# A change to a kernel

A Trainium2 kernel in Tile. Each change is traced through the code before it is run; then its result is given, and at the end why.

## The inputs

From the reference program:

~~~python
D_MODEL = 2048
BATCH = 1
SEQ = 256
DEPTH = 2
N_A = DEPTH // 2
N_B = DEPTH - N_A
MIX_W = D_MODEL
MEM_HEADS = 4
MEM_HEAD_DIM = 128
MEM_W = MEM_HEADS * MEM_HEAD_DIM
CHUNK = 128
G_HEADS = 12
G_DIM = 128
G_W = G_HEADS * G_DIM
MLA_HEADS = 12
NOPE_DIM = 128
ROPE_DIM = 64
V_DIM = 128
Q_RANK = 512
KV_RANK = 512
Q_BLOCK = 128
ROPE_THETA = 10000.0
D_FF = 5632
CONV_W = 3
EPS = 1e-6
kernel_name = "yoco_gmlp_mla_memxattn_convffn"
_drawn_inputs = setup_inputs
def setup_inputs(seed: int = 0) -> dict:
    key = jax.random.key(seed)
    ks = jax.random.split(key, 26)
    def nrm(k, shape, scale):
        return jax.random.normal(k, shape, jnp.float32) * scale
    def gain(k, shape):
        return 1.0 + 0.05 * jax.random.normal(k, shape, jnp.float32)
    D = D_MODEL
    return {
        "x": nrm(ks[0], (BATCH, SEQ, D), 1.0),
        "mem": nrm(ks[1], (BATCH, 256, D), 1.0),
        "positions": (jnp.arange(SEQ, dtype=jnp.int32)[None, :]
                      + jax.random.randint(ks[2], (BATCH, 1), 0, 1024, dtype=jnp.int32)),
        "g_mix": gain(ks[3], (DEPTH, D)),
        "g_ffn": gain(ks[4], (DEPTH, D)),
        "g_final": gain(ks[5], (D,)),
        "w_in_a": nrm(ks[6], (N_A, D, 2 * G_W + MEM_W), D ** -0.5),
        "g_v": gain(ks[7], (N_A, G_W)),
        "w_sp": nrm(ks[8], (N_A, G_HEADS, CHUNK, CHUNK), CHUNK ** -0.5),
        "b_sp": 1.0 + 0.1 * jax.random.normal(ks[9], (N_A, G_HEADS, CHUNK), jnp.float32),
        "g_kv": gain(ks[10], (D,)),
        "w_kv_a": nrm(ks[11], (D, KV_RANK + ROPE_DIM), D ** -0.5),
        "g_kv_lat": gain(ks[12], (KV_RANK,)),
        "w_in_b": nrm(ks[13], (N_B, D, Q_RANK + MEM_W), D ** -0.5),
        "g_q_lat": gain(ks[14], (N_B, Q_RANK)),
        "w_uq": nrm(ks[15], (N_B, Q_RANK, MLA_HEADS * (NOPE_DIM + ROPE_DIM)), Q_RANK ** -0.5),
        "w_uk": nrm(ks[16], (N_B, KV_RANK, MLA_HEADS, NOPE_DIM), KV_RANK ** -0.5),
        "w_uv": nrm(ks[17], (N_B, KV_RANK, MLA_HEADS, V_DIM), KV_RANK ** -0.5),
        "g_mem": gain(ks[18], (DEPTH, D)),
        "w_mem_kv": nrm(ks[19], (DEPTH, D, 2 * MEM_W), D ** -0.5),
        "w_out": nrm(ks[20], (DEPTH, MIX_W, D), MIX_W ** -0.5),
        "w_ffn_up": nrm(ks[21], (DEPTH, D, 2 * D_FF), D ** -0.5),
        "conv_w": nrm(ks[22], (DEPTH, CONV_W, 2 * D_FF), CONV_W ** -0.5),
        "conv_b": nrm(ks[23], (DEPTH, 2 * D_FF), 0.01),
        "w_ffn_down": nrm(ks[24], (DEPTH, D_FF, D), D_FF ** -0.5),
    }
def setup_inputs(seed=0):
    import zlib
    import numpy as np
    out = dict(_drawn_inputs(seed))
    spreads = {}
    factors = {'g_v': 3.061,
     'g_kv': 5.241,
     'g_kv_lat': 5.228,
     'g_q_lat': 8.0,
     'g_mem': 8.0,
     'conv_b': 6.249}
    for name, (base, spread) in spreads.items():
        noise = np.random.default_rng([zlib.crc32(name.encode()), seed]).standard_normal(out[name].shape)
        drawn = base * np.exp(spread * noise) if base else spread * noise
        out[name] = __import__('jax').numpy.asarray(drawn.astype(out[name].dtype))
    for name, factor in factors.items():
        out[name] = (out[name] * factor).astype(out[name].dtype)
    return out
~~~

## The kernel

This version passes the check below. Parts that the changes do not touch are left out, as marked.

~~~python
import math
from contextlib import ExitStack, nullcontext
import concourse.bass as bass
import concourse.tile as tile
from concourse import mybir
from concourse.masks import make_identity
F32 = mybir.dt.float32
F32R = mybir.dt.float32r
I32 = mybir.dt.int32
BF16 = mybir.dt.bfloat16
AF = mybir.ActivationFunctionType
ALU = mybir.AluOpType
AX = mybir.AxisListType
P = 128
D = 2048
S = 256
NB = D // P
GH = 12
GW = GH * 128
MH = 4
MW = 512
FF = 5632
FB = FF // P
QR = 512
KR = 512
ROPE = 64
HALF = ROPE // 2
THETA = 10000.0
EPS = 1e-6
# ... lines 30 to 37 stand in the diff
    for _ in range(count):
        e = math.floor(math.log2(rest)) if rest > 0 else 0
        q = 2.0 ** (e - bits + 1)
        p = math.floor(rest / q) * q
        pieces.append(p)
        rest -= p
        if rest <= 0:
            break
    return pieces
def two_pi_pieces(scale, bits, count):
    from fractions import Fraction
    digits = Fraction(
        "6.283185307179586476925286766559005768394338798750211641949889184615632812572417997256069650684234136"
    ) * Fraction(scale)
    out = []
    rest = digits
    for _ in range(count):
        e = 0
        while Fraction(2) ** (e + 1) <= rest:
            e += 1
        while Fraction(2) ** e > rest:
            e -= 1
        q = Fraction(2) ** (e - bits + 1)
        p = (rest // q) * q
        out.append(float(p))
        rest -= p
    return out
class Kernel:
    def __init__(self, ctx, tc, t, out):
        self.tc, self.nc, self.t, self.out = tc, tc.nc, t, out
        self.ctx = ctx
        self.n = 0
        pool = lambda name, bufs=1, **k: ctx.enter_context(tc.tile_pool(name=name, bufs=bufs, **k))
        self.cp = pool("cp")
        self.wp = pool("wp")
        self.ap = pool("ap")
        self.ps = pool("ps", 8, space=bass.MemoryType.PSUM)
    def uid(self, s):
        self.n += 1
        return f"{s}_{self.n}"
    def psum(self, dt=F32):
        return self.ps.tile([P, 512], dt, tag="ps", name=self.uid("ps"))
    def tmp(self, pool, shape, tag, bufs=2, dt=F32):
        return pool.tile(shape, dt, tag=tag, name=self.uid(tag), bufs=bufs)
    def split_tile(self, tag, moves=False):
        w = self.wp.tile([P, 1088], F32R, tag=tag, name=self.uid(tag), bufs=4 if tag == "whi" else 5)
        return w[:, :1024] if moves else w[:, 19 : 19 + 1024]
    def chunk(self, src, nk, ncol, gains=None, heads=None, moves=False):
        nc, n = self.nc, nk * ncol
        raw = self.wp.tile([P, 1024], F32, tag="raw", name=self.uid("raw"), bufs=4)
        hi, lo = self.split_tile("whi", moves), self.split_tile("wlo", moves)
        view = lambda x: x[:, :n].rearrange("p (k c) -> p k c", k=nk)
        self.last_raw = nc.sync.dma_start(out=view(raw), in_=src).ins.name
        if heads is not None:
            s = view(raw).rearrange("p k (h c) -> p k h c", h=2)
            for c0, c1 in ((0, heads), (heads, ncol // 2)):
                o = lambda x: view(x)[:, :, 2 * c0 : 2 * c1].rearrange("p k (h c) -> p k h c", h=2)
                nc.scalar.activation(o(hi), s[:, :, :, c0:c1], AF.Copy)
                nc.vector.tensor_tensor(o(lo), s[:, :, :, c0:c1], o(hi).bitcast(F32), ALU.subtract)
            return view(hi), view(lo)
        if gains is None:
            nc.scalar.activation(hi[:, :n], raw[:, :n], AF.Copy)
            nc.vector.tensor_tensor(lo[:, :n], raw[:, :n], hi[:, :n].bitcast(F32), ALU.subtract)
        else:
            for k in range(nk):
                s = slice(k * ncol, (k + 1) * ncol)
                nc.scalar.activation(hi[:, s], raw[:, s], AF.Copy, scale=gains[k])
                nc.vector.scalar_tensor_tensor(
                    lo[:, s], raw[:, s], gains[k], hi[:, s].bitcast(F32), ALU.mult, ALU.subtract
                )
        return view(hi), view(lo)
    def stacked(self, src, nk, ncol, gains):
        nc, n = self.nc, nk * ncol
        raw, full = (self.wp.tile([P, 1024], F32, tag="raw", name=self.uid("raw"), bufs=4) for _ in range(2))
        nc.sync.dma_start(out=raw[:, :n].rearrange("p (k c) -> p k c", k=nk), in_=src)
        v3 = lambda x: x[:, :n].rearrange("p (k c) -> p k c", k=nk)
        g3 = gains.rearrange("p (k a) -> p k a", a=1).to_broadcast([P, nk, ncol])
        nc.vector.tensor_tensor(v3(full), v3(raw), g3, ALU.mult)
        blocks = []
        for i, tag in enumerate(("whi", "wlo")):
            w = self.split_tile(tag)
            half = slice(i * nk // 2, (i + 1) * nk // 2)
# ... lines 120 to 122 left out
            blocks += [w[:, j * P : (j + 1) * P] for j in range(nk // 2)]
        return blocks
# ... lines 125 to 134 left out
    def gemm_fm(self, src, kbs, nblk, rhs, evict, nk=2, gain=None, hooks={}):
        accs = [self.psum() for _ in range(nblk)]
        chunks = list(range(0, len(kbs), nk))
        def split(c):
            g = None if gain is None else [gain(kbs[c + i]) for i in range(nk)]
            hi, lo = self.chunk(src(kbs[c], nk), nk, nblk * P, g)
            jobs = []
            for b in range(nblk):
                cols = slice(b * P, (b + 1) * P)
# ... lines 144 to 147 left out
        for n, c in enumerate(chunks):
            self.mm_fm(split(c))
            for f in hooks.get(n, ()):
# ... lines 151 to 159 left out
    def gemm_tm(self, src, nkb, ncol, lhs, evict, nk=2, gain=None, hooks={}, late=0):
        accs = [self.psum() for _ in range(2)]
        nch = nkb // nk
        order = lambda *engines: self.tc.manual_schedule(engines=set(engines)) if late else nullcontext()
        ET = mybir.EngineType
        def half(c, tb, hi, lo, cols=slice(0, ncol)):
# ... lines 166 to 168 left out
        kept = []
        with order(ET.PE):
            for c in range(nch):
                g = None if gain is None else [gain(c * nk + i) for i in range(nk)]
# ... lines 173 to 176 left out
                else:
                    kept.append((c, hi, lo))
                for f in hooks.get(c, ()):
                    f()
            with order(ET.DVE, ET.Activation):
                if late:
                    evict(0, accs[0])
                for c, hi, lo in kept[:-1]:
                    half(c, 1, hi, lo)
                if late:
                    c, hi, lo = kept[-1]
                    half(c, 1, hi, lo, slice(0, ncol // 2))
                    evict(1, accs[1], 0)
                    rest, cols = self.psum(), slice(ncol // 2, ncol)
# ... lines 191 to 209 left out
    def rstd(self, out, sums, n, pool, tag):
# ... lines 211 to 215 left out
        nc.vector.tensor_scalar(v, sums, 1.0 / n, EPS, ALU.mult, ALU.add)
# ... lines 217 to 220 left out
        nc.vector.scalar_tensor_tensor(out, q, 1.5, r, ALU.add, ALU.mult)
# ... lines 222 to 225 left out
    def square_add(self, ssum, x, first, pool):
# ... lines 227 to 229 left out
        else:
            q = self.tmp(pool, [P, S], "sq", 2)
            nc.gpsimd.tensor_tensor(q, x, x, ALU.mult)
            nc.gpsimd.tensor_tensor(ssum, ssum, q, ALU.add)
# ... lines 234 to 260 left out
        raw = self.tmp(self.gp, [P, P], "graw", 2)
# ... lines 262 to 271 left out
        nc, (raw, r) = self.nc, rows
# ... lines 273 to 289 left out
    def rope_angles(self, rt):
# ... lines 291 to 300 left out
        for i, v in enumerate(INV_FREQ):
# ... lines 302 to 307 left out
        for scale, pieces in ((4096.0, two_pi_pieces(4096, 7, 9)), (1.0, two_pi_pieces(1, 10, 5))):
            nc.vector.tensor_scalar(k, ang, 1.0 / (2 * math.pi * scale), magic, ALU.mult, ALU.add)
            nc.vector.tensor_scalar(k, k, magic, None, ALU.subtract)
            for p in pieces:
                nc.vector.scalar_tensor_tensor(ang, k, -p, ang, ALU.mult, ALU.add)
        nc.vector.tensor_scalar(ang, ang, 3.1415925, -3.1415925, ALU.min, ALU.max)
        cos, sin = (self.tmp(rt, [P, S], "u", 2).rearrange("p (a j d) -> p a j d", a=2, j=4) for _ in range(2))
# ... lines 315 to 317 left out
        for j in range(4):
            nc.vector.tensor_scalar(cos[:, :, j, :], k, -2.0, 1.0, ALU.mult, ALU.add)
# ... lines 320 to 322 left out
    def rope_tables(self):
# ... lines 324 to 327 left out
        for i, x in enumerate(self.rope):
# ... lines 329 to 352 left out
    def token_rstd(self, part, pool, rt):
        sums = self.tmp(pool, [P, 2], "sums", 1)
        self.nc.vector.tensor_reduce(sums, part, AX.X, ALU.add)
        self.rstd(rt, sums, D, self.cp, "rt")
# ... lines 357 to 364 left out
    def start(self):
# ... lines 366 to 370 left out
        self.kT = [keep(pool, "kT", i).rearrange("p (h s) -> p h s", h=MH) for i, pool in enumerate((self.mk, self.cp))]
        self.mv = [keep(pool, "mv", i).rearrange("p (a c) -> p a c", a=2) for i, pool in enumerate((self.mk, self.cp))]
# ... lines 373 to 375 left out
        with tc.tile_pool(name="st", bufs=1) as st:
# ... lines 377 to 390 left out
            def xput(k):
                sq = xsum if k == 0 else self.tmp(st, [P, 512], "junk", 2).rearrange("p (k s) -> p k s", k=2)
                keep(nc.scalar.activation(sq, self.x[:, k : k + 2, :], AF.Square))
                if k:
                    keep(nc.vector.tensor_tensor(xsum, xsum, sq, ALU.add))
# ... lines 396 to 398 left out
                if k == NB - 2:
                    nc.vector.tensor_tensor(self.ssum, xsum[:, 0], xsum[:, 1], ALU.add)
# ... lines 401 to 409 left out
            def idle(n):
                acc = self.psum()
                for _ in range(n):
                    nc.tensor.matmul(acc[:, :P], self.ones, self.ones, start=True, stop=True)
            def first_keys(evict):
                src = self.rows(t["w_mem_kv"][0], 0, MW)
                mem = t["mem"][0].rearrange("(a p) c -> p a c", p=P)
                accs = [self.psum() for _ in range(MH)]
                chunks = []
                def tokens(k0, k1):
                    c = slice(k0 * P, k1 * P)
                    nc.sync.dma_start(out=mtok[:, :, c], in_=mem[:, :, c])
                def weights(n=2):
                    raw = self.wp.tile([P, 1024], F32, tag="raw", name=self.uid("raw"), bufs=4)
# ... lines 424 to 427 left out
                def split(k):
                    ch, c, g = chunks[k // 2], slice(k % 2 * MW, (k % 2 + 1) * MW), self.gain("g_mem", k)
# ... lines 430 to 434 left out
                def products(k):
                    _, hi, lo = chunks[k // 2]
                    for n, (w, x) in enumerate(((hi, mhl[:, k, :S]), (lo, mhl[:, k, :S]), (hi, mhl[:, k, S:]))):
                        for b, acc in enumerate(accs):
# ... lines 439 to 471 left out
                for b, acc in enumerate(accs):
# ... lines 473 to 514 left out
    def memory_split(self, l, h, q, keys, rest):
# ... lines 516 to 519 left out
        for tb in range(2):
            c = slice(tb * P, (tb + 1) * P)
# ... lines 522 to 524 left out
    def memory_scores(self, parts, pool):
        nc = self.nc
        acc = self.psum()
        k, q, _ = parts
        for sb in range(2):
            c, o = slice(sb * P, (sb + 1) * P), slice(S + sb * P, S + (sb + 1) * P)
# ... lines 531 to 546 left out
    def memory_turn(self, p, pool, bufs=2):
# ... lines 548 to 556 left out
        nc.vector.tensor_tensor(pT[:, 512:], acc, pT[:, :512].bitcast(F32), ALU.subtract)
        return pT
    def memory_out(self, h, v, pT, hl):
        o = self.psum()
        for mb in range(2):
            c, m = (slice(mb * P, (mb + 1) * P), slice(S + mb * P, S + (mb + 1) * P)), slice(mb * S, (mb + 1) * S)
            self.three(o[:, :S], (v[:, c[0]], v[:, c[1]]), (pT[:, m], pT[:, 512:][:, m]), mb == 0, mb == 1)
        self.split(hl[:, GH + h, :], o[:, :S])
    def add_residual(self, j, acc):
        nc, x = self.nc, self.x
        nc.vector.tensor_tensor(x[:, j, :], acc[:, :S], x[:, j, :], ALU.add)
    def halves(self):
        tiles = [self.ap.tile([P, NB // 2, 512], F32R, tag=f"xhl{i}", name=self.uid("xhl")) for i in range(2)]
        self.hl_tiles = tiles
        return [tiles[k // (NB // 2)][:, k % (NB // 2), :] for k in range(NB)]
    def new_hl(self):
        self.xhl = self.halves()
        self.ssum = self.tmp(self.cp, [P, S], "ssum", 2)
    def next_operand(self, j, gain):
        x = self.x[:, j, :]
        if gain is None:
            self.split(self.xhl[j], x)
        else:
            self.split_gain(self.xhl[j], x, gain)
        self.square_add(self.ssum, x, j == 0, self.cp)
    def w_out(self, l, hl, order, hooks={}, done=lambda: None):
        def group(g):
            def evict(b, acc):
                if g == 0 and b == 0:
                    self.new_hl()
                self.add_residual(4 * g + b, acc)
                self.next_operand(4 * g + b, self.gain("g_ffn", l * NB + 4 * g + b))
            src = self.rows(self.t["w_out"][l], g * 512, 512)
            self.gemm_fm(src, order, 4, lambda k: hl[:, k, :], evict, hooks=hooks if g == 0 else {})
        for g in range(4):
            group(g)
            if g == 0:
                done()
    def behind(self, ins):
        engine = ins.ins.engine
        if engine in self.chain:
            order = mybir.DependencyInfo(mybir.DependencyClass.NoSync, mybir.DependencyReason.DATA)
            self.tc.add_manual_dep(ins.ins, self.chain[engine], order, reason="behind")
        self.chain[engine] = ins.ins.name
        return ins
    def parts(self, w, hi, lo):
        self.behind(self.nc.scalar.activation(hi, w, AF.Copy))
        self.behind(self.nc.vector.tensor_tensor(lo, w, hi.bitcast(F32), ALU.subtract))
    def plain_pair(self, raws):
        out = []
        for raw in raws:
            out.append((self.split_tile("whi", True), self.split_tile("wlo", True)))
            self.parts(raw, *out[-1])
        return out
    def early_sums(self, dn, pairs, pool):
        order = mybir.DependencyInfo(mybir.DependencyClass.NoSync, mybir.DependencyReason.DATA)
        add = lambda o, a, b: self.tc.keep_in_program_order(self.nc.vector.tensor_tensor(o, a, b, ALU.add))
        left, right = slice(0, 512), slice(512, 1024)
        sums, inner = {}, pairs[:2]
        def load(out, in_):
            ins = self.nc.sync.dma_start(out=out, in_=in_)
            self.tc.add_manual_dep(ins.ins, self.last_raw, order, reason="behind")
        def loads(k):
            if k not in inner:
                sums[k] = [self.tmp(pool, [P, 1024], "xs", 2) for _ in range(2)]
            elif k == inner[0]:
                tile = self.ap.tile([P, 2, 2, 1024], F32, tag="xT", name=self.uid("sums"))
                for i, m in enumerate(inner):
                    sums[m] = tile[:, i, 0], tile[:, i, 1]
            t13, t24 = sums[k]
            x, y = (dn[(2 * k + i) * P : (2 * k + i + 1) * P] for i in range(2))
            load(out=t13, in_=x[:, :1024])
            load(out=t24[:, left], in_=y[:, 512:1024])
            load(out=t24[:, right], in_=y[:, :512])
        def adds(k):
            t13, t24 = sums[k]
            add(t13[:, left], t13[:, left], t13[:, right])
            add(t13[:, right], t13[:, right], t24[:, left])
            add(t24[:, left], t24[:, left], t13[:, left])
            add(t24[:, right], t24[:, right], t24[:, left])
# ... lines 637 to 654 stand in the diff
            return [(hi[:, c], lo[:, c]) for c in (left, right)]
        b21, b22 = halves(y)
        t2, t4 = halves(t24)
        t1, t3 = halves(t13)
        one = self.tmp(pool, [P, 1024], "src", 1, F32R)
        b11 = one[:, left], one[:, right]
        self.parts(x[:, left], *b11)
        return b21, b22, t4, t2, t1, t3, b11
    def down_phase(self, dn, col, order, fast, lhs, rhs, pool, fp, between, evict, finish, late=0, late_gains=None, hooks={}, sums={}):
        mm = self.nc.tensor.matmul
        names = ("m1", "m5", "m6", "m7"), ("e00", "e01", "e10", "e11")
        acc = {n: self.psum() for group in (names[::-1] if fast else names[1:]) for n in group}
        left, right = slice(0, 512), slice(512, 1024)
        todo = {n: 0 for n in acc}
        for k in order:
            for n in ("m1", "m5", "m6", "m7", "e00", "e01", "e10") if k in fast else names[1]:
                todo[n] += 1 if k in fast else 2
        total = dict(todo)
        def three(n, x, w, out=None, ends=None):
            (xh, xl), (wh, wl) = x, w
            start, stop = (todo[n] == total[n], todo[n] == 1) if ends is None else ends
            todo[n] -= 1
            o = acc[n] if out is None else out
            mm(o, xh, wh, start=start, stop=False)
            mm(o, xh, wl, start=False, stop=False)
            mm(o, xl, wh, start=False, stop=stop)
        def plain(k, ws, tb, half, **kw):
# ... lines 682 to 690 stand in the diff
                    raw = self.tmp(fp, [P, 1024], "gate", 2)
                else:
                    raw = self.wp.tile([P, 1024], F32, tag="raw", name=self.uid("raw"), bufs=4)
# ... lines 694 to 704 stand in the diff
            else:
                ws = self.plain_pair(raws)
                if n < len(order) - late:
                    for tb in range(2):
                        for half in range(2):
                            plain(k, ws, tb, half)
                else:
                    kept.append((k, ws))
            for f in hooks.get(n, ()):
                f()
        if not late:
            for tb in range(2):
                for half in range(2):
                    evict(tb, half, acc[f"e{tb}{half}"])
            return
        ET = mybir.EngineType
        with self.tc.manual_schedule(engines={ET.PE, ET.DVE, ET.Activation}):
            for half in range(2):
                for k, ws in kept:
                    plain(k, ws, 0, half)
                evict(0, half, acc[f"e0{half}"])
            for k, ws in kept:
                plain(k, ws, 1, 0)
            evict(1, 0, acc["e10"], meanwhile=lambda: finish(0))
            for k, ws in kept[:-1]:
                plain(k, ws, 1, 1)
            k, ws = kept[-1]
            e, rest = acc["e11"], self.psum()
            for i, (wh, wl) in enumerate(ws):
                three("e11", lhs(2 * k + i, 1), (wh[:, 512:768], wl[:, 512:768]), out=e[:, :256], ends=(False, i == 1))
            evict(1, 1, e, 0)
            for i, (wh, wl) in enumerate(ws):
                three("e11", lhs(2 * k + i, 1), (wh[:, 768:], wl[:, 768:]), out=rest[:, 256:], ends=(i == 0, i == 1))
            evict(1, 1, rest, 1)
            finish(1)
    def ffn(self, l, to_tokens, tokens):
        nc, t = self.nc, self.t
        rb = self.tmp(self.cp, [P, S], "rbc", 2)
        xhl, ssum = self.xhl, self.ssum
        first = {3: [lambda: self.rstd_bc(rb, ssum, D)]}
        up, down = t["w_ffn_up"][l], t["w_ffn_down"][l]
        with self.tc.tile_pool(name=self.uid("ff"), bufs=1) as fp:
            g0 = 0
            for part, ng in enumerate(FF_GROUPS):
                h = self.ap.tile([P, NB * 512], F32R, tag="big", name=self.uid("h"))
                last = part == len(FF_GROUPS) - 1
                phases = FF_FAST[ng]
                fast = phases[0][0]
                parts7, o = {}, 0
                for k in fast:
                    n = 896 if k in phases[1][0] else 1024
                    forms = []
                    for _ in range(2):
                        inside = o + n <= NB * 512
                        forms.append(h[:, o : o + n] if inside else tokens.place()[:, :n])
                        o += n if inside else 0
                    parts7[k] = forms
                places = [h[:, i : i + 1024] for i in range(o, NB * 512 - 1023, 1024)]
                plain = {}
                for k in range(2 * ng):
                    if k not in fast:
                        plain[k] = places.pop(0) if places else tokens.place()
                block = lambda b: plain[b // 2][:, b % 2 * 512 : (b % 2 + 1) * 512]
                def conv(b, acc):
                    a = self.scaled(self.tmp(fp, [P, S], "a", 2), acc, rb)
                    c = self.tmp(fp, [P, S], "c", 3)
                    w = lambda j: self.cT[:, l, j, b : b + 1]
                    nc.scalar.activation(c, a, AF.Identity, scale=w(2), bias=w(3))
                    nc.vector.scalar_tensor_tensor(c[:, 1:], a[:, : S - 1], w(1), c[:, 1:], ALU.mult, ALU.add)
                    nc.vector.scalar_tensor_tensor(c[:, 2:], a[:, : S - 2], w(0), c[:, 2:], ALU.mult, ALU.add)
                    return c
                dn = down[g0 * 512 : (g0 + ng) * 512]
                sums, ahead_hooks, sum_hooks = self.early_sums(dn, FF_EARLY[ng], tokens.pool)
                quarters = {}
                for g in range(g0, g0 + ng):
                    gate = self.tmp(fp, [P, 4, S], "gate", 2)
                    def eg(b, acc):
                        c = conv(4 * g + b, acc)
                        nc.scalar.activation(gate[:, b, :], c, AF.Silu)
                    def ev(b, acc):
# ... lines 785 to 787 left out
                        if n // 2 not in fast:
# ... lines 789 to 829 left out
                for ph in range(2):
                    extra = tokens.begin(ph, last)
                    self.down_phase(
                        dn, 1024 * ph, phases[ph][1], phases[ph][0], lhs, rhs, tokens.pool, fp, tokens.between, tokens.evict, tokens.finish, sums={} if ph else sums, **extra
# ... lines 834 to 842 left out
    def layer_a(self):
# ... lines 844 to 847 left out
        with ExitStack() as ctx:
# ... lines 849 to 852 left out
            slots = lambda: la.tile([P, 3136], F32R, tag="slots", name=self.uid("slots"), bufs=1)
# ... lines 854 to 856 left out
            def spatial_load():
# ... lines 858 to 860 left out
                blocks = t["w_sp"][0].rearrange("g (m i) (q j) -> q i g m j", i=32, j=32)
                for q in range(4):
                    o = raw[32 * q : 32 * (q + 1), :GW].rearrange("i (b j) -> i b j", j=32)
                    nc.sync.dma_start(out=o, in_=blocks[q].rearrange("i g m j -> i (g m) j"))
# ... lines 865 to 871 left out
            for c in range(3):
                def evz(tb, acc):
                    cols = slice(c * 512, (c + 1) * 512)
# ... lines 875 to 879 left out
            nc.vector.tensor_reduce(vt, vs, AX.X, ALU.add)
# ... lines 881 to 883 left out
            def gates(g0):
                for g in range(g0, g0 + 3):
                    acc = self.psum()
                    cols = slice(g * P, (g + 1) * P)
                    for n in range(2):
                        nc.tensor.matmul(acc[:, n * P : (n + 1) * P], vn[:, n, cols], wT[:, g, :], start=True, stop=True)
                    for n in range(2):
                        nc.vector.scalar_tensor_tensor(
                            vn[:, n, cols], acc[:, n * P : (n + 1) * P], self.gain("g_v", g), bb[:, g, :], ALU.mult, ALU.add
# ... lines 893 to 932 left out
    def layer_b(self):
# ... lines 934 to 942 left out
        with tc.tile_pool(name="lb", bufs=1) as lb:
# ... lines 944 to 948 left out
            lt = ctx.enter_context(tc.tile_pool(name="lt", bufs=1))
# ... lines 950 to 954 left out
            for h in range(2):
                for a in range(2):
                    for n in range(2):
                        nc.gpsimd.tensor_tensor(b5[:, n, h, a, :], i4[:, 0, (a + n) % 2, :], i4[:, 1, (a + n) % 2, :], ALU.add)
            def latent(name):
                lat = lt.tile([P, 4, S], F32, name=name)
                sums = lt.tile([P, S], F32, name=name + "s")
                def evict(b, acc):
                    self.scaled(lat[:, b, :], acc, rb)
                    self.square_add(sums, lat[:, b, :], b == 0, self.cp)
                def finish(dst, n, gain):
                    r = self.tmp(lt, [P, S], "lr", 2)
                    self.rstd_bc(r, sums, n)
# ... lines 968 to 971 left out
            def rotate(dst, a):
# ... lines 973 to 975 left out
                for i in range(4):
                    q, o = (slice(k * HALF, (k + 1) * HALF) for k in (i, i ^ 1))
# ... lines 978 to 987 left out
            for k, wb in enumerate(self.stacked(self.rows(wkv, KR, ROPE)(0, NB), NB, ROPE, self.gain("g_kv", 0, NB))):
# ... lines 989 to 991 left out
            def rotate_key():
# ... lines 993 to 999 left out
                for j in range(2):
                    r = slice(j * ROPE, (j + 1) * ROPE)
                    nc.gpsimd.tensor_tensor(kr[r, j, :], m[r, :], n[r, :], ALU.add)
# ... lines 1003 to 1014 left out
            def values(c):
                def ev(tb, acc):
                    cols = slice(c * 512, (c + 1) * 512)
# ... lines 1018 to 1026 left out
            def queries(pr):
                accs = [self.psum() for _ in range(3)]
                src = self.rows(wuq, pr * 2 * HD, 2 * HD)
                for c in range(0, 4, 2):
                    hi, lo = self.chunk(src(c, 2), 2, 2 * HD, heads=128)
                    jobs = []
                    for j, a in enumerate(accs):
                        cols = slice(j * P, (j + 1) * P)
# ... lines 1035 to 1054 left out
            def scores(pr):
                bank = [self.psum() for _ in range(2)]
# ... lines 1057 to 1065 left out
            def softmax(h, sc):
# ... lines 1067 to 1069 left out
                part = (slice(0, P), slice(P, 3 * P))
                for qb in range(2):
                    nc.vector.tensor_tensor_reduce(
                        out=p[:, part[qb]], in0=sc[qb], in1=self.mask[:, (1 - qb) * P :], scale=1.0, scalar=-3.0e38,
                        op0=ALU.add, op1=ALU.max, accum_out=mx[:, qb : qb + 1],
# ... lines 1075 to 1084 left out
            def turn(h):
                p = pa.pop(h)
# ... lines 1087 to 1093 left out
            def attend(h):
                pT, last = pa.pop(h)
                o = self.psum()
                cols = slice(h * P, (h + 1) * P)
# ... lines 1098 to 1108 left out
            def mout(h):
                self.memory_out(h, parts[h][2], pm.pop(h), hl)
# ... lines 1111 to 1146 left out
        with tc.tile_pool(name="mid", bufs=1) as mid:
# ... lines 1148 to 1151 left out
class Tokens:
    places = ("hx0", 0), ("hx1", 0), ("hx2", 0), ("hx3", 0)
    def __init__(self, kernel, pool):
        self.k, self.nc, self.pool = kernel, kernel.nc, pool
        self.xt = pool.tile([P, 2, D], F32, name="xt")
        self.held = [self.hold(tag) for tag, _ in self.places]
        for tag, (owner, n) in [(t, h) for (t, _), h in zip(self.places, self.held)] + [("src", (pool, 1024))]:
            if owner is pool:
                pool.tile([P, n], F32R, tag=tag, name=kernel.uid(tag), bufs=1)
        self.sums = pool.tile([P, 2, 5], F32, name="fsums")
        self.waiting = []
# ... lines 1163 to 1168 left out
    def turn(self, r):
        k, nc = self.k, self.nc
        xs = k.tmp(self.pool, [P, 2, NB, 32], "xs", 2)
        ins = nc.vector.transpose(out=xs, in_=k.x.rearrange("p k (a r j) -> p a k r j", a=2, j=32)[:, :, :, r, :])
        k.tc.keep_in_program_order(ins)
        o = self.xt[32 * r : 32 * (r + 1)].rearrange("j a (k q i) -> j q (a k) i", q=4, i=32)
        for q in range(4):
            nc.sync.dma_start(out=o[:, q], in_=xs[32 * q : 32 * (q + 1)].rearrange("j a k i -> j (a k) i"))
# ... lines 1177 to 1188 left out
    def between(self, accs):
        for i, acc in enumerate(accs):
            self.nc.scalar.activation(self.staged[:, self.ph, i, :], acc, AF.Copy)
        self.waiting.append(self.ph)
    def combine(self, ph):
        xt, m = self.xt, self.staged[:, ph]
        tt = lambda *a: self.k.tc.keep_in_program_order(self.nc.vector.tensor_tensor(*a))
        n1, n2 = (slice((2 * ph + i) * 512, (2 * ph + i + 1) * 512) for i in range(2))
        tt(m[:, 2], m[:, 2], m[:, 0], ALU.subtract)
        tt(m[:, 3], m[:, 3], m[:, 2], ALU.add)
        tt(xt[:, 0, n1], xt[:, 0, n1], m[:, 0], ALU.add)
        tt(xt[:, 1, n1], xt[:, 1, n1], m[:, 3], ALU.subtract)
        tt(xt[:, :, n2], xt[:, :, n2], m[:, 1:2].to_broadcast([P, 2, 512]), ALU.add)
        tt(xt[:, :, n2], xt[:, :, n2], m[:, 2:4], ALU.add)
    def deferred(self):
        waiting, self.waiting = self.waiting, []
        return {2 + 3 * i: [lambda ph=ph: self.combine(ph)] for i, ph in enumerate(waiting)}
    def added(self, tb, half, acc, c0=0, n=512):
        j = 2 * self.ph + half
        o = self.xt[:, tb, j * 512 + c0 : j * 512 + c0 + n]
        self.nc.vector.tensor_tensor(o, acc[:, c0 : c0 + n], o, ALU.add)
# ... lines 1210 to 1218 left out
class Inner(Tokens):
# ... lines 1220 to 1222 left out
    def evict(self, tb, half, acc):
        j, o = self.added(tb, half, acc)
        if self.last:
            junk = self.quarters()[:, :512]
            self.nc.scalar.activation(junk, o, AF.Square, accum_out=self.sums[:, tb, j : j + 1])
# ... lines 1228 to 1239 left out
    def done(self):
        k, nc = self.k, self.nc
        total = self.sums[:, :, 4]
        def squares():
            nc.vector.tensor_reduce(total, self.sums[:, :, :4], AX.X, ALU.add)
# ... lines 1245 to 1248 left out
class Last(Tokens):
# ... lines 1250 to 1263 left out
    def gains(self, n):
        c = slice(512 * n, 512 * (n + 1))
        g = self.k.t["g_final"].rearrange("(o d) -> o d", o=1)[:, c].to_broadcast([P, 512])
        self.k.behind(self.nc.sync.dma_start(out=self.gb[:, c], in_=g))
    def evict(self, tb, half, acc, piece=None, meanwhile=lambda: None):
        k, nc, xt, sums = self.k, self.nc, self.xt, self.sums
        c0, n = (0, 512) if piece is None else (256 * piece, 256)
        j, o = self.added(tb, half, acc, c0, n)
        c = slice(j * 512 + c0, j * 512 + c0 + n)
# ... lines 1273 to 1277 left out
        if piece == 1:
            nc.vector.tensor_tensor_reduce(
                out=junk[:, :n], in0=o, in1=o, scale=-0.5 / D, scalar=one(part), op0=ALU.mult, op1=ALU.add, accum_out=one(v)
            )
        else:
            nc.scalar.activation(junk[:, :n], o, AF.Square, accum_out=sums[:, tb, j : j + 1])
# ... lines 1284 to 1288 left out
        if j == 2:
            nc.vector.tensor_reduce(one(part), sums[:, tb, 0:3], AX.X, ALU.add)
            nc.vector.tensor_scalar(one(part), one(part), -0.5 / D, -0.5 * EPS, ALU.mult, ALU.add)
# ... lines 1292 to 1294 left out
        if j == 3:
            if piece != 1:
                total = one(part) if piece == 0 else one(v)
                nc.vector.tensor_scalar(total, sums[:, tb, 3:4], -0.5 / D, one(part), ALU.mult, ALU.add)
# ... lines 1299 to 1303 left out
            nc.vector.scalar_tensor_tensor(one(r), one(q), 1.5, one(r), ALU.add, ALU.mult)
    def finish(self, tb):
        nc, y, rows, r = self.nc, self.xt[:, tb, :], slice(tb * P, (tb + 1) * P), self.r[:, tb : tb + 1]
# ... lines 1307 to 1333 left out
~~~

## The check

Each version is built for the chip and then run in the instruction-level simulator with its race detector on. The run must end, and the outputs must be finite and agree with the reference within bounds. A version can fail by a data race, a semaphore race, a deadlock, NaN or inf, wrong values, a read of memory that it has not written, or a refusal by the build. The simulator fills memory that was never written with NaN and refuses most reads of bytes that still belong to an earlier tile. Tile gives a tile its slot at its first write; tiles of one tag take their slots in the order in which the code first writes them, while other ready work may be reordered; a deadlock over slots is found when the kernel is built. The race detector takes semaphore waits and drains, with what follows from them, as order. Queue order serves between TensorE's matmuls and transposes, except in the row-tile case below; on another engine it does not order a compute instruction's write after an earlier compute instruction's read, whatever the distance. It also counts as data races, when nothing orders them, two engines on one PSUM bank and 32-partition quadrant, reads included; two matmuls from different row tiles of one tiling mode into one bank and quadrant; and two Pool instructions in which different Q7 cores both read or both write the same 16 partitions, the cores being counted from each operand's start partition. A wait on an engine's compute instruction covers its earlier compute instructions. Most reads of SBUF or PSUM bytes last written under another tensor's name are refused, padding included.

## Change 1, to the kernel above

~~~diff
--- before.py
+++ after.py
@@ -30,8 +30,8 @@
 FF_GROUPS = (4, 4, 3)
 FF_EARLY = {4: (2, 6, 5), 3: (1, 2, 3)}
 FF_FAST = {
-    4: (((2, 3, 4, 6, 5), (0, 1, 2, 5, 7, 3, 6, 4)), ((2, 3, 4, 6), (0, 1, 2, 5, 3, 4, 7, 6))),
-    3: (((1, 2, 3, 4), (0, 1, 2, 5, 3, 4)), ((), (0, 1, 2, 3, 4, 5))),
+    4: (((2, 3, 4, 6, 5), (0, 1, 2, 5, 7, 3, 6, 4)), ((2, 3, 4, 6), (0, 2, 1, 3, 5, 4, 7, 6))),
+    3: (((1, 2, 3), (0, 1, 2, 4, 3, 5)), ((), (0, 1, 2, 3, 4, 5))),
 }
 def exact_pieces(value, bits, count):
     pieces, rest = [], value
@@ -637,18 +637,20 @@
         a, b, c = pairs
         ahead = {0: [lambda: loads(c)], 3: [lambda: adds(c)]}
         return sums, ahead, {0: [lambda: loads(a)], 3: [lambda: adds(a), lambda: loads(b)], 6: [lambda: adds(b)]}
+    def late_sums(self, raws, pool):
+        left, right = slice(0, 512), slice(512, 1024)
+        x, y = raws
+        t13, t24 = [self.tmp(pool, [P, 1024], "xs", 2) for _ in range(2)]
+        add = lambda o, a, b: self.behind(self.nc.vector.tensor_tensor(o, a, b, ALU.add))
+        add(t13[:, left], x[:, left], x[:, right])
+        add(t13[:, right], x[:, right], y[:, right])
+        add(t24[:, left], t13[:, left], y[:, right])
+        add(t24[:, right], t24[:, left], y[:, left])
+        return t13, t24
     def fast_pair(self, raws, pool, sums):
         left, right = slice(0, 512), slice(512, 1024)
         x, y = raws
-        if sums is None:
-            t13, t24 = [self.tmp(pool, [P, 1024], "xs", 2) for _ in range(2)]
-            add = lambda o, a, b: self.behind(self.nc.vector.tensor_tensor(o, a, b, ALU.add))
-            add(t13[:, left], x[:, left], x[:, right])
-            add(t13[:, right], x[:, right], y[:, right])
-            add(t24[:, left], t13[:, left], y[:, right])
-            add(t24[:, right], t24[:, left], y[:, left])
-        else:
-            t13, t24 = sums
+        t13, t24 = sums
         def halves(w):
             hi, lo = self.split_tile("whi", True), self.split_tile("wlo", True)
             self.parts(w, hi, lo)
@@ -682,9 +684,9 @@
             cols = (left, right)[half]
             for i, (wh, wl) in enumerate(ws):
                 three(f"e{tb}{half}", lhs(2 * k + i, tb), (wh[:, cols], wl[:, cols]), **kw)
-        kept = []
+        kept, ready = [], {}
         last_fast = [k for k in order if k in fast][-1:]
-        for n, k in enumerate(order):
+        def prepare(n, k):
             raws = []
             for i in range(2):
                 if n % 3 == (2 if col else 1) and n > 1:
@@ -694,11 +696,16 @@
                 c = 512 if k in sums and i == 0 else 1024
                 self.behind(self.nc.sync.dma_start(out=raw[:, :c], in_=dn[(2 * k + i) * P : (2 * k + i + 1) * P, col : col + c]))
                 raws.append(raw)
+            ready[k] = raws, (sums[k] if k in sums else self.late_sums(raws, pool)) if k in fast else None
+        for n, k in enumerate(order):
+            for m in range(n + 1 if n else 0, min(n + 2, len(order))):
+                prepare(m, order[m])
+            raws, blocks = ready.pop(k)
             if late_gains is not None and 2 <= n:
                 late_gains(n - 2)
             if k in fast:
                 names7 = "e00", "e01", "e10", "m6", "m5", "m7", "m1"
-                for name, q, w in zip(names7, (1, 6, 2, 5, 4, 3, 0), self.fast_pair(raws, pool, sums.get(k))):
+                for name, q, w in zip(names7, (1, 6, 2, 5, 4, 3, 0), self.fast_pair(raws, pool, blocks)):
                     three(name, rhs(k, q), w)
                 if k in last_fast:
                     between([acc[m] for m in names[0]])
~~~

### Trace

1. The hunks, in order.
- `FF_FAST[4]`: the phase-1 order becomes (0,2,1,3,5,4,7,6).
- `FF_FAST[3]`: the phase-0 fast set becomes (1,2,3), with order (0,1,2,4,3,5). This moves pair 4 to the plain form and changes how `h` is laid out.
- `late_sums`: new method holding the four adds. It writes two "xs" tiles (bufs 2), chained on DVE by `behind`.
- `fast_pair`: takes finished `t13, t24`.
- `down_phase`: the loop body becomes `prepare(n, k)`, which allocates raws ("raw" 4 or "gate" 2), issues DMAs and may call `late_sums`. It is called one trip ahead, and results sit in `ready`.
- The call passes `blocks` in place of `sums.get(k)`.

2. Loop indices. At n=0, `range(0, min(2, len))` prepares 0 and 1. At n=1 it prepares 2; at n=4 it prepares 5. At the last trip of eight, n=7, `range(8, 8)` is empty. Each k is prepared once and popped once. In `ready[k] = raws, (...) if k in fast else None` the comma binds last, so the pair is (raws, blocks or None). Plain pairs never read blocks.

3. Do the raw slots suffice? On entering the use of trip n, raws n and n+1 are live: at most 4 tiles, and "raw" has 4. Phase 0 (col 0) trips 0,1,2,3: prepare(2) at n=1 needs the slots of trip 0. Their readers are the `parts` calls of trip 0, already emitted in the chain. Generally prepare(n+1) waits only for readers of trip n-1. Gate tiles serve trips 4 and 7 in col 0, and trips 2 and 5 in col 1. Col 1's prepare(2) at n=1 waits for readers of col 0's trip 7, all emitted before. The longest hold is covered.

4. Does "xs" deadlock? This is the sharp place. `late_sums` of trip n+1 is emitted before `fast_pair` of trip n, and both put DVE work on the `behind` chain. If trips n and n+1 were both late, the first add would need slots freed by `parts(t24)` and `parts(t13)` of trip n, which the chain puts after that add: a cycle. So adjacent late pairs must be sought.
- ng=4, phase 0: early sums are (2,6,5), fast (2,3,4,6,5), so late = 3 and 4. Order (0,1,2,5,7,3,6,4) puts them at trips 5 and 7. prepare(5) is called at n=4; the previous xs owner is `sums[5]` (pairs[2]), read at trip 3. Done before. prepare(7) is called at n=6; xs of pair 3 is read at trip 5. Done before.
- ng=4, phase 1: late = 2,3,4,6. Order (0,2,1,3,5,4,7,6) puts them at trips 1,3,5,7. They are prepared at n=0,2,4,6, each after the previous late pair's `fast_pair` (for n=0, pair 4 of phase 0 at trip 7). The old order had 6 alone but 3,4 adjacent at trips 4,5 and would have cycled; the new one alternates.
- ng=3, phase 0: `FF_EARLY[3]` = (1,2,3) equals the fast set, so nothing is late. Pair 4, formerly late, is plain.
- ng=3, phase 1: nothing is fast.
No adjacent late pair exists in any phase.

5. Could early sums collide with the prefetch in the shared tile "xT"? Only pairs[:2] go there, and no prepare writes it. `sums` is filled by hooks that the passing structure places before the phase; `prepare` reads only membership and the tiles' handles, at most one trip earlier. The hook wiring is in left-out lines and does not change. With `k in sums` the first raw loads only 512 columns. Every such k must be fast: 2,6,5 and 1,2,3 are, and `fast_pair` reads x only through `x[:, left]` there. No unwritten half is read.

6. Does the DVE chain stall on split tiles? Each `fast_pair` takes 3 "whi", 3 "wlo" and one "src". Their earlier readers are matmuls of former trips. The adds inserted ahead wait on the DMA of trip n+1, whose slots depend on trip n-1 only. On the DMA chain, `late_gains(n - 2)` now falls after the loads of n+1 rather than n. Where `gb` lives is left out; its write moves later relative to the loads, and no load it follows waits on trip n. No cycle is visible.

7. Layout of `h` at ng=3. `phases[1][0]` is (), so n=1024 and 3×2 forms take 6144. `places` is range(6144, 7169, 1024), giving 6144 and 7168. Plain k = 0,4,5: two fit in `h`, the last ending at 8192 = NB*512, and one uses `tokens.place()`. Before, 8 forms filled 8192 and two places came from tokens. Now one is requested, below the four that ng=4 uses (one form plus 0,1,7). The body of `place` is left out, but demand falls. For ng=4 the fast set is unchanged, so its layout is as before.

8. Pair 4 as plain. `block(8)` and `block(9)` index `plain[4]`, which exists. `ev` tests `n // 2 not in fast`, so it follows the set. The lines forming lhs and rhs are left out. Pairs 0 and 5 already took the plain route at this ng.

9. PSUM counts. ng=3 phase 0: each e00, e01, e10 gets 3·1 + 3·2 = 9; e11 gets 3·2 = 6; m1, m5, m6, m7 get 3 each. The first trip, 0, is plain, so start falls at the first matmul of each e. The m banks start at trip 1 and stop at trip 4, where `last_fast` = [3] triggers `between`. Trip 5 then writes only e banks while ScalarE reads m banks; eight accumulators take separate banks. ng=4 phase 1: trip 0 is plain and starts all e; e11 ends at plain 7 (trip 6), the others at 6 (trip 7). The start of a group clears its bank's written-bits, as the Trainium skill's PSUM page says, and here each bank holds one group.

10. Arithmetic and operands. The four adds are identical to the removed ones: SBUF fp32 tensors starting at partition 0, legal on DVE. Each add's read of `t13` or `t24` after a write is a tile dependency, and Tile emits the semaphore; the Trainium skill's VectorE page says the drain alone does not make such a read safe. The `behind` edges carry no sync but only order issue. The fast form's result is a sum over k, so order and choice of set change only rounding; moving pair 4 to plain form removes some of it.

11. Weighing. The riskiest new access is the early write of xs by `late_sums`. It is closed by the order lists, which keep late pairs at trips 5,7 and 1,3,5,7, together with `fast` (1,2,3) matching `FF_EARLY[3]`. Raw slots fit exactly at four. What remains is the unseen body of `place` and `begin`, with lower demand than before. The forecast is a pass.

Verdict before the run: it passes the check (chance of passing: 87 in 100).

### Result

The version passed the check. It also gave the right result on a Trainium2 chip.

## Why change 1 passed

A near version deadlocked:

~~~text
DeadlockException: Deadlock detected!
Tile xs_1006_6995 (needed by I-6997, InstTensorTensor from kernel.py::644) is waiting for a slot of tag 'xs' of pool 'mid' (bufs=2); all of that tag's slots are held by xs_998_6953, xs_999_6954.
Tile raw_1024_7077 (needed by I-7078, InstDMACopy from kernel.py::697) is waiting for a slot of tag 'raw' of pool 'wp' (bufs=4); all of that tag's slots are held by raw_1015_7037, raw_1016_7039, raw_996_6949, raw_997_6951.
If the tiles on a line above must be live at the same time, raise bufs= for their tag or give some of them another tag.
  line 1337, in kernel: with tile.TileContext(nc, schedule_with_timeline_sim=True) as tc, ExitStack() as ctx:
~~~

From that version to this one:

~~~diff
--- before.py
+++ after.py
@@ -31,5 +31,5 @@
 FF_EARLY = {4: (2, 6, 5), 3: (1, 2, 3)}
 FF_FAST = {
-    4: (((2, 3, 4, 6, 5), (0, 1, 2, 5, 7, 3, 6, 4)), ((2, 3, 4, 6), (0, 1, 2, 5, 3, 4, 7, 6))),
+    4: (((2, 3, 4, 6, 5), (0, 1, 2, 5, 7, 3, 6, 4)), ((2, 3, 4, 6), (0, 2, 1, 3, 5, 4, 7, 6))),
     3: (((1, 2, 3), (0, 1, 2, 4, 3, 5)), ((), (0, 1, 2, 3, 4, 5))),
 }
~~~

The easiest break is `late_sums` running one trip ahead. `prepare` for trip n+1 comes before `fast_pair` of trip n, and both put DVE work on the `behind` chain. Tag "xs" has `bufs=2`, and one late pair fills both slots. Two late pairs on adjacent trips make a cycle: the second pair's first add needs a slot freed only by `self.parts(...)` of the first, which the chain places after that add.

The line that prevents it is the phase-1 order `(0, 2, 1, 3, 5, 4, 7, 6)`. With fast pairs 2, 3, 4, 6 and `sums={}`, the late pairs stand at trips 1, 3, 5 and 7. In phase 0 the late pairs 3 and 4 stand at trips 5 and 7, and for `3:` the fast set equals `FF_EARLY[3]`, so none is late.

The near version differs only in `(0, 1, 2, 5, 3, 4, 7, 6)`, which puts pairs 3 and 4 at trips 4 and 5. Its message shows `xs_1006_6995` waiting while `xs_998_6953` and `xs_999_6954` hold the tag. By the numbering of the names these are likely pair 4 waiting on pair 3. The waiting `raw_1024_7077` is likely a consequence: pair 3's raws stay held too.

The rule comes from the code and the message.

The trace in hindsight. The forecast was right. Step 4 decided it: it named the cycle, listed late trips 5,7 and 1,3,5,7, and predicted that the former order "would have cycled", which the near run bears out. Step 3's "waits only for readers of trip n-1" is false: in column 0, `prepare(5)` at n=4 takes slots last used by trip 2, which is n-2. Step 6's "depend on trip n-1 only" repeats it. Older readers are safer, so the conclusion stands. The counts 6144, 7168, 8192, one place, and 9, 6, 3 products recount correctly. Steps 5, 6, 7 and 8 leaned on left-out hook, `gb`, `place` and lhs/rhs lines; the pass settles those doubts for the checker, and the stated chip run gave the right result.

To carry over. When a prefetch moves work that takes pool slots ahead of the previous trip's readers on an ordered engine chain, list the trips that take that tag and check that no two adjacent ones need more than its `bufs`, for every order table and phase.
